# A change to a kernel

A Trainium2 kernel in raw Bass. Each change is traced through the code before it is run; then its result is given, and at the end why.

## The inputs

From the reference program:

~~~python
D_MODEL = 1024
BATCH = 1
SEQ = 512
DEPTH = 2
N_MIXERS = 2
MIX_WIDTH = D_MODEL
X_WIDTH = D_MODEL // 4
N_X_HEADS = 4
X_HEAD_DIM = X_WIDTH // N_X_HEADS
SEQ_MIX_WIDTH = MIX_WIDTH - X_WIDTH
LIN_HEAD_DIM = 128
N_LIN_HEADS = SEQ_MIX_WIDTH // LIN_HEAD_DIM
CONV_WIDTH = 4
CHUNK = 64
SB_HEAD_DIM = 64
N_SB_HEADS = SEQ_MIX_WIDTH // SB_HEAD_DIM
SB_BLOCK = 128
N_MEM = 256
D_FF = 4 * D_MODEL
EPS = 1e-6
N_A_LAYERS = (DEPTH + 1) // 2
N_B_LAYERS = DEPTH // 2
IN_A = 4 * SEQ_MIX_WIDTH + 2 * N_LIN_HEADS + X_WIDTH
IN_B = 3 * SEQ_MIX_WIDTH + X_WIDTH
DEPTH_2 = 1
HG_HEADS = 8
HG_DK = 128
HG_DV = D_MODEL // HG_HEADS
HG_KW = HG_HEADS * HG_DK
HG_VW = HG_HEADS * HG_DV
HG_CHUNK = 32
CONV_WIDTH_2 = D_MODEL
CONV_K = 31
IN_SIZES = (HG_KW, HG_KW, HG_VW, HG_VW, CONV_WIDTH_2, CONV_WIDTH_2, D_MODEL, D_MODEL)
IN_SPLITS = tuple(int(s) for s in np.cumsum(IN_SIZES)[:-1])
N_IN = sum(IN_SIZES)
PEER_HEADS = 8
PEER_NKEYS = 128
PEER_EXPERTS = PEER_NKEYS * PEER_NKEYS
def setup_inputs(seed=0):
    out = dict(first_inputs(seed))
    for name, value in second_inputs(seed + 1).items():
        if name != "x":
            out[name + "_2"] = value
    return out
def setup_inputs(seed=0):
    import zlib
    import numpy as np
    out = dict(_drawn_inputs(seed))
    spreads = {}
    factors = {'mem_norm': 3.521,
     'dt_bias_a': 8.0,
     'ada_b_2': 7.698,
     'norm1_g_2': 8.0,
     'lb_logits_2': 3.765,
     'hg_norm_g_2': 8.0,
     'conv_b_2': 64.0,
     'conv_ln_g_2': 64.0,
     'conv_ln_b_2': 64.0,
     'norm2_g_2': 40.023,
     'final_g_2': 7.812}
    for name, (base, spread) in spreads.items():
        noise = np.random.default_rng([zlib.crc32(name.encode()), seed]).standard_normal(out[name].shape)
        drawn = base * np.exp(spread * noise) if base else spread * noise
        out[name] = jnp.asarray(drawn.astype(out[name].dtype))
    for name, factor in factors.items():
        out[name] = (out[name] * factor).astype(out[name].dtype)
    return out
~~~

## The kernel

This version passes the check below. Parts that the changes do not touch are left out, as marked.

~~~python
from contextlib import ExitStack
import concourse.bass as bass
from concourse import mybir
F32 = mybir.dt.float32
F32R = mybir.dt.float32r
U32 = mybir.dt.uint32
ALU = mybir.AluOpType
ACT = mybir.ActivationFunctionType
AX_X = mybir.AxisListType.X
P = 128
SEQ = 512
D = 1024
DT = D // P
TT = SEQ // P
DEPTH = 2
XW = D // 4
# ... lines 17 to 29 left out
LEVELS = 7
HH = 8
CONV_B = 31
PH = 8
NKEY = 128
TOPK = 16
HP = 2 * PH
RING = 4
UNIT_K = 8
UNIT_N = 256
# ... lines 40 to 46 stand in the diff
class Unit:
    def __init__(self, u, src, cols, slot, load, before):
        self.u, self.src, self.cols = u, src, cols
        self.slot, self.load, self.before = slot, load, before
        self.then = None
def build(nc, a, out):
    ctx = ExitStack()
    with ctx:
        def sb(name, shape, dt=F32):
            return ctx.enter_context(nc.sbuf_tensor(name, shape, dt))
        def sem(name):
            return ctx.enter_context(nc.semaphore(name))
        ring = sb("weight_ring", [P, RING, UNIT_K * UNIT_N])
        X = sb("residual", [P, DT, SEQ])
        with nc.sbuf_tensor("split_normed", [P, DT, SEQ], F32R) as split_H:
            pass
        H = sb("normed", [P, DT, SEQ])
# ... lines 64 to 66 left out
        ARENA = 24960
        with nc.sbuf_tensor("split_arena", [P, ARENA], F32R) as split_arena:
            pass
        arena = sb("arena", [P, ARENA])
        ident = sb("ident", [P, P])
# ... lines 72 to 77 left out
        zeros = sb("zeros", [P, P])
        level_mask = sb("level_mask", [P, LEVELS, P])
# ... lines 80 to 92 left out
        memv = sb("mem_values", [P, DEPTH, 2, XW])
# ... lines 94 to 96 left out
        psum = [ctx.enter_context(nc.psum_tensor(f"bank{i}", [P, 512], F32)) for i in range(8)]
        voff = {}
        at = 0
        for name, n in VROWS:
            voff[name] = at
            at += n
        VN = at
        def vcol(name, i):
            return vec[:, voff[name] + i:voff[name] + i + 1]
        def region(off, tiles, width=SEQ):
# ... lines 107 to 112 stand in the diff
        s_mem = sem("mem_landed")
        s_vec = sem("vectors_landed")
        s_const = sem("constants_built")
# ... lines 116 to 118 left out
        count = {"aux": 0, "unit": 0}
        uses = [0] * 8
        units = []
        def aux(bank):
            count["aux"] += 1
            uses[bank] += 1
            return Tile(psum_full, count["aux"], bank, uses[bank])
        slot_units = [[] for _ in range(RING)]
        def unit(src, cols=UNIT_N, slots=RING):
            held = slot_units[len(units) % slots]
            u = Unit(len(units), src, cols, len(units) % slots, len(held) + 1, held[-1] if held else None)
            held.append(u)
            units.append(u)
            return u
# ... lines 133 to 138 stand in the diff
        ada_units, ada_tiles = [], []
        def follow(u):
# ... lines 141 to 146 left out
        def close_ada():
            first = ada_tiles[-1].end if ada_tiles else 0
# ... lines 149 to 151 left out
        def column_units(w, first, n, ada=False):
# ... lines 153 to 209 left out
        GH = 3
# ... lines 211 to 304 left out
        zga_units, zga_tiles = column_units(w2, Z_GA, D // UNIT_N)
        hg_sums = [aux(4 + h % 4) for h in range(HH)]
        ya_units, ya_tiles = column_units(a["w_a_2"][0], 0, D // UNIT_N)
        wo_units, wo_tiles = column_units(a["w_out_2"][0], 0, D // UNIT_N)
        split_units(ya_units + wo_units)
        norms.append(aux(4))
        key_turn = [aux(4 + i) for i in range(HP // 4)]
        SG = 2
        pq_units, pq_tiles, tok_turns, peer_scores = [], [], [], [[]]
        wq = k_major(a["peer_wq_2"][0])
# ... lines 315 to 321 stand in the diff
        peer_scores.append([aux(4 + i) for i in range(HP // 4)])
# ... lines 323 to 332 stand in the diff
        k_f = region(LH * SEQ, LH)
        v_f = region(2 * LH * SEQ, LH)
# ... lines 335 to 339 left out
        beta6 = arena[0:LH, A_SMALL:A_SMALL + SEQ]
        gc6 = arena[0:LH, A_SMALL + SEQ:A_SMALL + 2 * SEQ]
# ... lines 342 to 393 left out
        wide_lo = split_region(A2 + DT * SEQ, DT)
        wide_w = [split_arena[:, F2 + i * 2048:F2 + (i + 1) * 2048].rearrange("p (s n) -> p s n", n=1024) for i in range(2)]
# ... lines 396 to 411 stand in the diff
        part_u, part_f = rs[:, 0:NE].bitcast(U32), rs[:, NE:2 * NE]
# ... lines 413 to 427 stand in the diff
        rstd_ready = sem("rstd_ready")
        norm_out = sem("normed_ready")
# ... lines 430 to 479 left out
        gate2_ready = sem("output_gate_ready")
        s_keys = sem("keys_landed")
# ... lines 482 to 499 stand in the diff
            eng.wait_ge(t.sem, t.n)
        def have(eng, t):
            eng.wait_ge(bank_out[t.bank], t.use)
        def free(pe, t):
            if t.use > 1:
                pe.wait_ge(bank_out[t.bank], t.use - 1)
# ... lines 506 to 513 left out
            def link(self, ins):
                self.eng.wait_ge(self.s, self.mark(ins))
            def wait(self, n):
                self.eng.wait_ge(self.s, n)
        def bc_mid(ap, n):
            return ap.unsqueeze(1).to_broadcast([ap.shape[0], n, ap.shape[1]])
        def bc_last(ap, n):
            return ap.unsqueeze(2).to_broadcast([ap.shape[0], ap.shape[1], n])
# ... lines 522 to 536 left out
        for name, _ in VROWS:
# ... lines 538 to 540 left out
        for name, n in VROWS:
            r = 0
            while r < n:
                j, p0 = divmod(voff[name] + r, P)
# ... lines 545 to 550 stand in the diff
            sp.dma_start(x_rows, a["x"].rearrange("o (t p) d -> p (o t) d", p=P)).then_inc(s_x, 16)
            sp.dma_start(mem_rows, a["mem"].rearrange("o (t p) d -> p (o t) d", p=P)).then_inc(s_mem, 16)
            def load(u):
                if u.before:
                    sp.wait_ge(half_done, 2 * (u.before.u + 1))
                sp.dma_start(ring[:, u.slot, 0:u.src.shape[1] * u.cols].rearrange("p (k n) -> p k n", n=u.cols),
                             u.src).then_inc(landed[u.slot], 16)
            def load_mlp(l):
                up, down = k_major(a["w_up"][l]), k_major(a["w_down"][l])
                with sp.Fori(0, QUARTERS) as i:
                    for j, u in enumerate(mlps[l]["units"]):
                        src = (up[:, :, bass.ds(i * (4 * UNIT_N) + j * UNIT_N, UNIT_N)] if j < 4 else
                               down[:, bass.ds(i * QT, QT), (j - 4) * UNIT_N:(j - 3) * UNIT_N])
                        sp.wait_ge(half_done, i * 16 + 2 * (u.before.u + 1))
                        sp.dma_start(ring[:, u.slot, :].rearrange("p (k n) -> p k n", n=UNIT_N),
                                     src).then_inc(landed[u.slot], 16)
# ... lines 567 to 579 left out
            for n in range(TT):
                have(sp, out_turn[n][0])
                have(sp, out_turn[n][1])
                sp.dma_start(out[0, n * P:(n + 1) * P, :], h_tok[:, n, :]).then_inc(stored, 16)
            sp.wait_ge(stored, 16 * TT)
        @block.gpsimd
        def _(pool):
# ... lines 587 to 608 left out
            for u in ada_units:
                if u.layer == 0:
                    pool.wait_ge(landed[u.slot], 16 * u.load)
                    pool.tensor_tensor(raw(u), raw(u), bc_last(c_col[:], UNIT_N), ALU.mult).then_inc(mod_scaled, 1)
# ... lines 613 to 623 left out
            def split_half(u, h, w, waits, at):
                part = raw(u)[:, :, h * P:(h + 1) * P]
                hi, lo = [x[:, (u.split + h) % w[0].shape[1], :].rearrange("p (k n) -> p k n", n=P) for x in w]
                for s_, v in waits:
                    pool.wait_ge(s_, v)
                pool.tensor_tensor(hi, part, bc_mid(ones[:], DT), ALU.mult).then_inc(split_hi, 1)
                pool.wait_ge(split_hi, at)
                pool.tensor_tensor(lo, part, f32(hi), ALU.subtract).then_inc(split_ready, 1)
# ... lines 632 to 647 left out
            for h in range(HH):
                for lv in range(LEVELS):
                    half = 1 << lv
# ... lines 651 to 655 left out
                    mid = b[:, :, half - 1:half].to_broadcast([P, SEQ // (2 * half), half])
                    pool.tensor_tensor(dif[:, :, 0:half], mid, b[:, :, 0:half], ALU.subtract)
                    pool.tensor_tensor(dif[:, :, half:], b[:, :, half:], mid, ALU.subtract).then_inc(h_sub, 1)
# ... lines 659 to 662 left out
            for i, u in enumerate(ya_units + wo_units):
                for h in range(2):
                    t = hg[HH - 1]["o"]
# ... lines 666 to 699 stand in the diff
            def norm_sum(t, width=SEQ, sq=None):
                i = nrm[0]
                nrm[0] += 1
                free(pe, t)
                for k in range(DT):
                    pe.wait_ge(sq_ready, DT * i + k + 1)
                    m = pe.matmul(psum[t.bank][:, 0:width], ones[:], sq[:, k, :] if sq is not None else
# ... lines 707 to 709 left out
                    else:
                        m.then_inc(psum_full, 1)
            def block_of(u, k, c, n=P):
                return ring[:, u.slot, k * u.cols + c:k * u.cols + c + n]
            def project(us, tiles, rhs, width=SEQ, ready=None):
                for j, u in enumerate(us):
                    pe.wait_ge(landed[u.slot], 16 * u.load)
                    for h in range(2):
# ... lines 718 to 724 left out
                        m.then_inc(half_done, 1)
                    modulation(u.then)
            def modulation(u):
# ... lines 728 to 734 left out
                for h in range(2):
                    pe.matmul(psum[t.bank][:, c + h:c + h + 1], mod_part[u.layer][:, u.ada % 2, h * P:(h + 1) * P], ones[:, 0:1],
                              start=True, stop=True).then_inc(half_done, 1)
# ... lines 738 to 740 left out
            def turn(t, parts):
                free(pe, t)
                at = 0
# ... lines 744 to 747 left out
                m.then_inc(psum_full, 1)
            def cross_attention(l):
                c = cross[l]
                q, kk, vv = memq_of[l], memk[:, l], memv[:, l]
                def scores(x):
                    r = slice((x % 2) * XD, (x % 2) * XD + XD)
                    for b in range(2):
# ... lines 755 to 760 left out
                        m.then_inc(psum_full, 1)
# ... lines 762 to 764 left out
                for x in range(XH):
# ... lines 766 to 777 left out
                    m.then_inc(psum_full, 1)
# ... lines 779 to 783 left out
            def split_product(u, h, w, t, a_hi, a_lo, ready):
                hi, lo = [x[:, (u.split + h) % w[0].shape[1], :].rearrange("p (k n) -> p k n", n=P) for x in w]
# ... lines 786 to 850 left out
            for g, d in enumerate(delta):
                heads = range(g * GH, (g + 1) * GH)
# ... lines 853 to 1031 left out
            def hgrn_kv(h):
# ... lines 1033 to 1038 left out
                m.then_inc(psum_full, 1)
            def hgrn_out(h):
# ... lines 1041 to 1050 left out
                m.then_inc(psum_full, 1)
# ... lines 1052 to 1055 left out
            for h in range(HH):
                def gate(k):
                    u, t = zg_units[h // 2], zg_tiles[h]
                    if k == 0:
                        pe.wait_ge(landed[u.slot], 16 * u.load)
                        free(pe, t)
                    m = pe.matmul(psum[t.bank][:], block_of(u, k, (h % 2) * P), H[:, k, :], start=k == 0, stop=k == DT - 1)
                    if k == DT - 1:
                        m.then_inc(half_done, 1)
# ... lines 1065 to 1068 left out
                m.then_inc(psum_full, 1)
                if h:
                    hgrn_kv(h - 1)
                for lv in range(LEVELS):
# ... lines 1073 to 1079 left out
                    m.then_inc(psum_full, 1)
# ... lines 1081 to 1091 left out
            for us, tiles, hi, lo, base in ((ya_units, ya_tiles, split_H, mixed_lo, IN_MIXED),
                                            (wo_units, wo_tiles, merged_hi, merged_lo, IN_MERGED)):
                for j, t in enumerate(tiles):
# ... lines 1095 to 1097 left out
                    split_product(u, h, wide_w, t, hi, lo, lambda k: pe.wait_ge(in_split, base + k + 1) if j == 0 else None)
# ... lines 1099 to 1102 left out
            def key_scores(n, i):
                t = peer_scores[n][i]
                free(pe, t)
                for x in pq_tiles[4 * i:4 * i + 4]:
                    have(pe, x)
                for j in range(4):
                    m = pe.matmul(blk(psum[t.bank], j), blk(pq_f[:, 4 * i + j, :], n), blk(keys_t, 4 * i + j), start=True,
                                  stop=True)
# ... lines 1111 to 1117 stand in the diff
                        for i in range(2):
# ... lines 1119 to 1149 stand in the diff
                    for j in range(4):
                        if n == 0:
                            normed(4 * i + j)
                    turn(out_turn[n][i], [blk(H[:, 4 * i + j, :], n) for j in range(4)])
        @block.scalar
        def _(act):
# ... lines 1156 to 1163 left out
            def norm_scale(t, src, ready, width=SEQ, scale=1.0 / D, sq=None):
# ... lines 1165 to 1176 left out
                act.activation(rstd[:, 0, 0:width], rstd[:, 0, 0:width], ACT.Exp, scale=-0.5).then_inc(rstd_ready, 1)
            def head_scale(tiles, base, src, scale, ready=None, tail=None):
                def finish(i):
# ... lines 1180 to 1186 left out
                    act.activation(rstd[:, i % 2, :], rstd[:, i % 2, :], ACT.Exp, scale=-0.5).then_inc(hr_ready, 1)
# ... lines 1188 to 1194 left out
            def take(t, dst, func=ACT.Copy, width=SEQ, rows=slice(0, P)):
                full(act, t)
                act.activation(dst, psum[t.bank][rows, 0:width], func).then_inc(bank_out[t.bank], 1)
# ... lines 1198 to 1215 left out
            def mlp(l):
                m = mlps[l]
                for k in range(DT):
                    act.wait_ge(norm_out, DT * pre_mlp[l] + k + 1)
                    act.activation(in_hi[:, k, :], H[:, k, :], ACT.Copy).then_inc(in_high, 1)
# ... lines 1221 to 1338 left out
            for h in range(SH):
                if h + 1 < SH:
                    logs(h + 1)
                for j, t in enumerate(stick[h]["sum"]):
# ... lines 1343 to 1345 left out
                    act.activation(attn_f[:, TT * (h % 2) + j, j * P:], psum[t.bank][:, j * P:],
                                   ACT.Exp).then_inc(bank_out[t.bank], 1)
# ... lines 1348 to 1354 left out
            act.activation(lb[:], lb[:], ACT.Exp).then_inc(lb_exp, 1)
# ... lines 1356 to 1376 left out
            act.activation(rstd[:, 1, :], psum[ln_mean.bank][:], ACT.Copy, scale=1.0 / D).then_inc(bank_out[ln_mean.bank], 1)
# ... lines 1378 to 1389 left out
            for h in range(HH):
                e = hg[h]
                for lv in range(LEVELS):
                    act.wait_ge(h_sub, h * (LEVELS + 1) + lv + 1)
                    act.activation(h_dif[:, lv % 2, :], h_dif[:, lv % 2, :], ACT.Exp).then_inc(h_exp, 1)
# ... lines 1395 to 1400 left out
                act.activation(h_eb, hb_f[:, h, :], ACT.Exp).then_inc(h_tail, 1)
# ... lines 1402 to 1410 left out
            for k, t in enumerate(zga_tiles):
                take(t, zga_f[:, k, :], ACT.Sigmoid)
# ... lines 1413 to 1418 left out
                act.wait_ge(merged, k + 1)
                act.activation(merged_hi[:, k, :], sqb[:, k % 2, :], ACT.Copy).then_inc(in_high, 1)
# ... lines 1421 to 1427 stand in the diff
                    for n in range(TT):
# ... lines 1429 to 1447 stand in the diff
                take(out_turn[n][0], h_tok[:, n, 0:512])
        @block.vector
        def _(dve):
# ... lines 1451 to 1453 left out
            def take(t, dst, width=SEQ, rows=slice(0, P)):
                full(dve, t)
                dve.tensor_copy(dst, psum[t.bank][rows, 0:width]).then_inc(bank_out[t.bank], 1)
# ... lines 1457 to 1462 left out
            def normalize_split(gain, hi, lo, base):
                nrm[0] += 1
                dve.wait_ge(rstd_ready, nrm[0])
                for k in range(DT + 1):
# ... lines 1467 to 1469 left out
                    if k:
                        dve.wait_ge(in_high, base + k)
                        dve.tensor_tensor(lo[:, k - 1, :], H[:, k - 1, :], f32(hi[:, k - 1, :]), ALU.subtract).then_inc(
                            in_split, 1)
            def add_branch(gain):
# ... lines 1475 to 1477 left out
                for k in range(DT + 1):
# ... lines 1479 to 1481 left out
                    if k:
                        ch.wait(marks[k - 1])
                        dve.tensor_tensor(X[:, k - 1, :], X[:, k - 1, :], Y[:, k - 1, :], ALU.add).then_inc(x_ready, 1)
            def sum_modulation(u):
                if u.layer:
                    dve.wait_ge(landed[u.slot], 16 * u.load)
                    dve.tensor_tensor(raw(u), raw(u), bc_last(c_col[:], UNIT_N), ALU.mult).then_inc(mod_scaled, 1)
                dve.wait_ge(mod_scaled, u.ada + 1)
                if u.ada >= 2:
                    dve.wait_ge(half_done, 2 * (ada_units[u.ada - 2].u + 1))
                dve.tensor_reduce(mod_part[u.layer][:, u.ada % 2, :], raw(u).rearrange("p k n -> p n k"), AX_X,
                                  ALU.add).then_inc(mod_sum, 1)
            def keep_modulation(layer):
                t = ada_tiles[layer]
                full(dve, t)
                dve.tensor_tensor(ada[:].rearrange("p a k -> p (a k)")[:, t.first:t.end], psum[t.bank][:, 0:t.end - t.first],
                                  vec[:, voff["ada_b_2"] + t.first:voff["ada_b_2"] + t.end], ALU.add).then_inc(
                    bank_out[t.bank], 1)
            def mlp(l):
                m = mlps[l]
                ch.link(dve.memset(Y[:, :, :], 0.0))
                if l == 0:
                    dve.sem_inc(up_ready, 2)
                with dve.Fori(0, QUARTERS) as i:
# ... lines 1506 to 1511 left out
                    for k, t in enumerate(m["down_tiles"]):
                        dve.wait_ge(t.sem, i * 16 + t.n)
                        dve.tensor_tensor(Y[:, k, :], Y[:, k, :], psum[t.bank][:], ALU.add).then_inc(bank_out[t.bank], 1)
            def cross_attention(l):
                c = cross[l]
                for x in range(XH):
# ... lines 1518 to 1527 left out
                    dve.tensor_tensor(prob, prob, bc_last(soft[:, 3, :], NMEM), ALU.mult).then_inc(prob_ready, 1)
# ... lines 1529 to 1570 left out
            for lv in range(LEVELS):
# ... lines 1572 to 1574 left out
                s3, d3 = chunks(src), chunks(dst)
# ... lines 1576 to 1593 left out
            for g, d in enumerate(delta):
                heads = range(g * GH, (g + 1) * GH)
# ... lines 1596 to 1818 left out
            for h in range(HH):
# ... lines 1820 to 1825 left out
                dve.tensor_tensor(chunks(score), chunks(psum[t.bank]), bc_mid(ident[:], TT), ALU.mult).then_inc(
                    bank_out[t.bank], 1)
                def pairs(lv):
                    half = 1 << lv
# ... lines 1830 to 1838 left out
                    dve.tensor_tensor(v[0][:, :, half:], v[3][:, :, half:], v[1][:, :, half:], ALU.mult).then_inc(h_pairs, 1)
# ... lines 1840 to 1868 left out
            for k, t in enumerate(ya_tiles):
# ... lines 1870 to 1873 left out
                part = sqb[:, k % 2, :]
                dve.tensor_tensor(part, psum[t.bank][:], zga_f[:, k, :], ALU.mult).then_inc(bank_out[t.bank], 1)
                have(dve, t)
                dve.tensor_tensor(part, part, yb_f[:, k, :], ALU.add).then_inc(merged, 1)
# ... lines 1878 to 1880 left out
            for k, t in enumerate(wo_tiles):
                full(dve, t)
                dve.scalar_tensor_tensor(X[:, k, :], psum[t.bank][:], ada[:, 2, k:k + 1], X[:, k, :], ALU.mult,
                                         ALU.add).then_inc(bank_out[t.bank], 1)
            modulate(1)
            s3 = score_s.rearrange("p (i c) -> p i c", c=P)
            left_keys = work_a.rearrange("p (i c) -> p i c", c=P)
            left_sums = work_a.rearrange("p (h c) -> p h c", c=TOPK * TOPK)
            sums = work_b
            def best16(groups, val, idx, src, left):
                for lo in (0, 8):
                    cur = src if lo == 0 else left
# ... lines 1893 to 1917 stand in the diff
                hit4 = sums.rearrange("p (h k x) -> p h k x", k=TOPK, x=TOPK)
                for side, dst in ((0, e_first), (1, e_second)):
                    ch.link(dve.tensor_scalar(part_u[:, es], pos2, 4 if side == 0 else 15, None,
                                              ALU.logical_shift_right if side == 0 else ALU.bitwise_and))
                    ch.link(dve.tensor_copy(part_f[:, es], part_u[:, es]))
# ... lines 1923 to 1999 stand in the diff
                        k = 4 * i + j
# ... lines 2001 to 2006 stand in the diff
            normalize(X, H, lambda k: vcol("final_g_2", k))
            for n in range(TT):
                take(out_turn[n][1], h_tok[:, n, 512:1024])
_INS = ["x", "mem", "mem_norm", "norm_pre_mix", "norm_post_mix", "norm_pre_mlp", "norm_post_mlp", "w_in_a", "conv_w_a",
        "a_log_a", "dt_bias_a", "onorm_a", "w_in_b", "w_mem_kv", "w_out", "w_up", "w_down", "c_2", "ada_w_2", "ada_b_2",
        "norm1_g_2", "w_in_2", "lb_logits_2", "hg_norm_g_2", "w_a_2", "conv_w_2", "conv_b_2", "conv_ln_g_2",
        "conv_ln_b_2", "w_b_2", "w_out_2", "norm2_g_2", "peer_wq_2", "peer_keys_2", "peer_u_2", "peer_v_2", "final_g_2"]
def kernel(**inputs):
    import numpy as np
    import concourse.bacc as bacc
# ... lines 2017 to 2024 stand in the diff
    build(nc, aps, out)
    return run(nc, [arrays], core_ids=[0]).results[0]["out"]
~~~

## The check

Each version is built for the chip and then run in the instruction-level simulator with its race detector on. The run must end, and the outputs must be finite and agree with the reference within bounds. A version can fail by a data race, a semaphore race, a deadlock, NaN or inf, wrong values, a read of memory that it has not written, or a refusal by the build. The simulator fills memory that was never written with NaN and refuses most reads of bytes that still belong to an earlier tile.

## Change 1, to the kernel above

~~~diff
--- before.py
+++ after.py
@@ -40,7 +40,12 @@
 QUARTERS = 4
 QT = FF // P // QUARTERS
 HALVES = 4
-GATHER = 16
+GROUP = 4
+NE = PH * TOPK
+NROW = TT * NE
+NGRP = NROW // GROUP
+BLK_GRP = NE // GROUP
+EARLY = 64
 class Tile:
     def __init__(self, sem, n, bank, use):
         self.sem, self.n, self.bank, self.use = sem, n, bank, use
@@ -107,6 +112,7 @@
             return arena[:, off:off + tiles * width].rearrange("p (t n) -> p t n", n=width)
         landed = [sem(f"weights_landed{i}") for i in range(RING)]
         half_done = sem("half_unit_done")
+        row_done = sem("row_summed")
         psum_full = sem("psum_full")
         bank_out = [sem(f"bank_read{i}") for i in range(8)]
         s_x = sem("x_landed")
@@ -133,6 +139,9 @@
         def half_tile(u, half, bank):
             uses[bank] += 1
             return Tile(half_done, 2 * u.u + half + 1, bank, uses[bank])
+        def row_tile(n, bank):
+            uses[bank] += 1
+            return Tile(row_done, NE * (n + 1), bank, uses[bank])
         def k_major(w):
             return w.rearrange("(k p) n -> p k n", p=P)
         ADA_N = 6 * D // P
@@ -315,7 +324,7 @@
         for g in range(PH // SG):
             for j in range(SG * g, SG * (g + 1)):
                 pq_units.append(unit(wq[:, :, UNIT_N * j:UNIT_N * (j + 1)], slots=2))
-                pq_tiles += [half_tile(pq_units[-1], h, (2 * j + h) % 4) for h in range(2)]
+                pq_tiles += [half_tile(pq_units[-1], h, (2 * j + h) % 4 if g < 2 else 2 + h) for h in range(2)]
             if g == 0:
                 tok_turns = [[aux(2 * (n % 2) + i) for i in range(2)] for n in range(TT)]
             peer_scores[0].append(aux(4 + g))
@@ -323,10 +332,10 @@
         peer_back = []
         row_sums = []
         for n in range(TT):
-            row_sums.append([aux(i) for i in range(2)])
-            peer_back.append([aux(2 + i) for i in range(2)])
+            row_sums.append([row_tile(n, 2 * (n % 2) + i) for i in range(2)])
             if n + 2 < TT:
                 peer_scores.append([aux(4 + i) for i in range(HP // 4)])
+            peer_back.append([aux(2 * (n % 2) + i) for i in range(2)])
         norms.append(aux(4))
         out_turn = [[aux(2 * (n % 2) + i) for i in range(2)] for n in range(TT)]
         q_f = region(0, LH)
@@ -396,16 +405,16 @@
         mod_gain = sb("modulated_gain", [P, 2, DT])
         pq_f = region(0, HP)
         key_rows = arena[:, F2:F2 + HP * P].rearrange("p (i d) -> p i d", d=P)
-        rows = arena[:, HP * SEQ:HP * SEQ + GATHER * D].rearrange("p (s d) -> p s d", d=D)
+        h_flat = H[:, :, :].rearrange("p a n -> p (a n)")
+        row_slots = [arena[:, HP * SEQ + i * 2 * D:HP * SEQ + (i + 1) * 2 * D] for i in range(8)] + [
+            ring[:, 0, :], ring[:, 1, :], h_flat[:, 0:2 * D], h_flat[:, 2 * D:4 * D]]
         keys_t, score_s = ring[:, 2, :], ring[:, 3, :]
         work_a, work_b = [memk[:, i, :, :].rearrange("p t n -> p (t n)") for i in range(2)]
         h_tok = Y[:, :, :].rearrange("p a n -> p (a n)").rearrange("p (t d) -> p t d", d=D)
-        y_acc = H[:, :, :].rearrange("p a n -> p (a n)").rearrange("p (t d) -> p t d", d=D)
         tk = sqb[:, :, :].rearrange("p a n -> p (a n)")
         top_v = tk[:, 0:HP * TOPK].rearrange("p (i k) -> p i k", k=TOPK)
         top_i = tk[:, HP * TOPK:2 * HP * TOPK].bitcast(U32).rearrange("p (i k) -> p i k", k=TOPK)
         top_f = tk[:, 2 * HP * TOPK:3 * HP * TOPK].rearrange("p (i k) -> p i k", k=TOPK)
-        NE = PH * TOPK
         best = tk[:, 3 * HP * TOPK:3 * HP * TOPK + NE].rearrange("p (h k) -> p h k", k=TOPK)
         pos_u = tk[:, 3 * HP * TOPK + NE:3 * HP * TOPK + 2 * NE].bitcast(U32).rearrange("p (h k) -> p h k", k=TOPK)
         rs = rstd[:, :, :].rearrange("p a n -> p (a n)")
@@ -413,15 +422,12 @@
         e_first, e_second = rs[:, 2 * NE:3 * NE], rs[:, 3 * NE:4 * NE]
         gates = [rs[:, (4 + i) * NE:(5 + i) * NE] for i in range(2)]
         experts = [rs[:, (6 + i) * NE:(7 + i) * NE].bitcast(U32) for i in range(2)]
-        expert_w = sb("expert_weight", [P, NE])
         iota16 = sb("iota16", [P, TOPK])
         iota_i = sb("iota16_int", [P, TOPK], mybir.dt.int32)
-        row_ids = sb("row_ids", [P, 2, TOPK], U32)
-        dots = sb("dots", [P, TOPK])
-        row_w = sb("row_weights", [P, TOPK])
-        y_sum = y_acc[:, 2, :]
-        diag = y_acc[:, 3, :].rearrange("p (k c) -> p k c", c=P)
-        gate_pass = sb("gate_pass", [P, 1])
+        dots = sb("dots", [P, 4, GROUP])
+        row_act = sb("row_gelu", [P, 4, GROUP])
+        y_sum = memv[:, :, :, :].rearrange("p l t w -> p (l t w)")
+        diag = [sb("row_diagonals", [P, GROUP, P]), level_mask[:, 0:GROUP, :]]
         gate_sum = sb("gate_sum", [P, 2, PH])
         sq_ready = sem("square_ready")
         sq_used = sem("square_summed")
@@ -482,18 +488,11 @@
         id_ready = sem("expert_ids_ready")
         soft_in = sem("gate_logits_ready")
         soft_out = sem("gate_exp_ready")
-        row_landed = [sem(f"row_landed{i}") for i in range(GATHER)]
-        ids_copied = sem("row_ids_copied")
-        pass_done = sem("slots_passed")
-        row_free = sem("row_free")
-        odd_free = sem("odd_row_free")
+        row_landed = [sem(f"row_landed{i}") for i in range(len(row_slots))]
         diag_ready = sem("diagonals_ready")
-        dots_taken = sem("dots_kept")
-        w_copied = sem("expert_weights_copied")
-        act_in = sem("expert_dots_ready")
-        act_out = sem("expert_gelu_ready")
-        y_ready = sem("expert_sum_ready")
-        y_taken = sem("expert_sum_taken")
+        dot_ready = sem("row_dot_ready")
+        gelu_ready = sem("row_gelu_ready")
+        gate_norm = sem("gates_normalized")
         gates_act = sem("gate_logs_ready")
         tok_exp = sem("token_decay_ready")
         def full(eng, t):
@@ -545,6 +544,28 @@
                 m = min(n - r, P - p0)
                 row_parts.append((vec_rows[p0:p0 + m, j, :], row_src[name][r:r + m, :]))
                 r += m
+        slot_of, held, fill = [], [], []
+        holder = [None] * len(row_slots)
+        filled = [0] * len(row_slots)
+        for r in range(NROW):
+            s = r % 8 if r < EARLY else (r - EARLY) % len(row_slots)
+            slot_of.append(s)
+            held.append(holder[s])
+            holder[s] = r
+            filled[s] += 1
+            fill.append(filled[s])
+        search_at = {}
+        for g, at in ((1, 0), (2, 5), (3, 9)):
+            search_at[0, g] = (at, 2)
+        for g in range(PH // SG):
+            search_at[1, g] = (14 + 4 * g, 2)
+            for n in range(2, TT):
+                search_at[n, g] = (BLK_GRP * (n - 1) + 8 * g + 1, 1)
+        PIECES = 8
+        search_end = {k: at + PIECES // pace - 1 for k, (at, pace) in search_at.items()}
+        exp_after = {e + 1: k for k, e in search_end.items()}
+        scores_after = {13: 1, **{BLK_GRP * (n - 1): n for n in range(2, TT)}}
+        norm_after = {e + 3: k for k, e in search_end.items()}
         block = ctx.enter_context(nc.Block())
         @block.sync
         def _(sp):
@@ -666,34 +687,17 @@
                     split_half(u, h, wide_w, ((landed[u.slot], 16 * u.load),
                                               (bank_out[t.bank], t.use) if i == 0 else (half_done, 2 * u.u + h - 1)),
                                u.split + h + 1)
-            pool.memset(gate_pass[:], 0.0).then_inc(pass_done, 1)
-            phase = 0
-            for n in range(TT):
-                for table in (a["peer_u_2"][0], a["peer_v_2"][0]):
-                    if phase % 2 == 0 and n:
-                        pool.wait_ge(odd_free, PH + n * NE // 2)
-                    with pool.Fori(0, PH // 2) as i:
-                        pool.wait_ge(pass_done, i * 9 + (phase * 36 + 1))
-                        pool.wait_ge(id_ready, i + (n * (PH // 2) + 1))
-                        pool.tensor_tensor(gate_pass[:], zeros[:, 0:1], zeros[:, 0:1], ALU.add).then_inc(pass_done, 1)
-                        for half in range(2):
-                            ch2 = pool.tensor_copy(row_ids[:, half, :],
-                                                   experts[n % 2][:, bass.ds(i * (2 * TOPK) + half * TOPK, TOPK)])
-                            ch2.then_inc(ids_copied, 1)
-                            for k in range(TOPK):
-                                if k % 4 == 0:
-                                    if k == 0:
-                                        pool.wait_ge(ids_copied, i * 2 + (phase * PH + half + 1))
-                                    pool.wait_ge(row_free, i * (2 * TOPK) + (phase * NE + half * TOPK + k + 4))
-                                    if phase % 2:
-                                        pool.wait_ge(odd_free, i * TOPK + (n * NE // 2 + half * TOPK // 2 + k // 2 + 2))
-                                    pool.wait_ge(pass_done, i * 9 + (phase * 36 + half * 4 + k // 4 + 2))
-                                    pool.tensor_tensor(gate_pass[:], zeros[:, 0:1], zeros[:, 0:1], ALU.add).then_inc(
-                                        pass_done, 1)
-                                pool.indirect_dma_start(rows[:, k, :], None, table,
-                                                        bass.IndirectOffsetOnAxis(ap=row_ids[:, half, k:k + 1], axis=0)
-                                                        ).then_inc(row_landed[k], 16)
-                    phase += 1
+            for r in range(NROW):
+                n, c = divmod(r, NE)
+                if c % (SG * TOPK) == 0:
+                    pool.wait_ge(id_ready, n * (PH // SG) + c // (SG * TOPK) + 1)
+                if held[r] is not None:
+                    pool.wait_ge(row_done, held[r] + 1)
+                elif slot_of[r] >= 8:
+                    pool.wait_ge(half_done, 2 * (pq_units[-1].u + 1))
+                pool.indirect_dma_start(row_slots[slot_of[r]], None, a["peer_uv"],
+                                        bass.IndirectOffsetOnAxis(ap=experts[n % 2][:, c:c + 1], axis=0)
+                                        ).then_inc(row_landed[slot_of[r]], 16)
         @block.tensor
         def _(pe):
             nrm = [0]
@@ -1111,7 +1115,26 @@
                 m.then_inc(psum_full, 1)
             for t in key_turn:
                 have(pe, t)
-            for g in range(PH // SG):
+            def sum_rows(i):
+                n = i // BLK_GRP
+                pe.wait_ge(diag_ready, GROUP * (i + 1))
+                if i % BLK_GRP == 0:
+                    for t in row_sums[n]:
+                        free(pe, t)
+                for j in range(GROUP):
+                    r = GROUP * i + j
+                    for t, c in zip(row_sums[n], (0, 512)):
+                        m = pe.matmul(psum[t.bank][:], diag[i % 2][:, j, :], row_slots[slot_of[r]][:, D + c:D + c + 512],
+                                      start=r % NE == 0, stop=r % NE == NE - 1)
+                    m.then_inc(row_done, 1)
+            def query_tile(x):
+                u, h, t = pq_units[x // 2], x % 2, pq_tiles[x]
+                pe.wait_ge(landed[u.slot], 16 * u.load)
+                free(pe, t)
+                for k in range(DT):
+                    m = pe.matmul(psum[t.bank][:], block_of(u, k, h * P), H[:, k, :], start=k == 0, stop=k == DT - 1)
+                m.then_inc(half_done, 1)
+            for g in range(2):
                 project(pq_units[SG * g:SG * (g + 1)], pq_tiles[2 * SG * g:2 * SG * (g + 1)], H, ready=normed if g == 0 else None)
                 if g == 0:
                     for n in range(TT):
@@ -1119,31 +1142,24 @@
                             turn(tok_turns[n][i], [blk(H[:, 4 * i + j, :], n) for j in range(4)])
                 key_scores(0, g)
             pre[0] += 1
+            for i in range(2 * SG * 2):
+                sum_rows(i)
+                query_tile(2 * SG * 2 + i)
+                if i % (2 * SG) == 2 * SG - 1:
+                    key_scores(0, 2 + i // (2 * SG))
             for i in range(HP // 4):
                 key_scores(1, i)
-            pe.sem_inc(odd_free, PH)
             for n in range(TT):
-                for t in row_sums[n]:
-                    free(pe, t)
-                    pe.matmul(psum[t.bank][:], zeros[:], level_mask[:, 0:TT, :].rearrange("p l c -> p (l c)"), start=True, stop=False)
-                with pe.Fori(0, PH) as i:
-                    for k in range(1, TOPK, 2):
-                        if k == 1:
-                            pe.wait_ge(diag_ready, i + (n * PH + 1))
-                        pe.wait_ge(row_landed[k], i * 16 + 16 * ((2 * n + 1) * PH + 1))
-                        for t, c in zip(row_sums[n], (0, 512)):
-                            m = pe.matmul(psum[t.bank][:], diag[:, k // 2, :], rows[:, k, c:c + 512], start=False, stop=False)
-                        m.then_inc(odd_free, 1)
-                pe.wait_ge(y_ready, n + 1)
-                for t, c in zip(row_sums[n], (0, 512)):
-                    pe.matmul(psum[t.bank][:], ident[:], y_acc[:, 0, c:c + 512], start=False, stop=False)
-                    pe.matmul(psum[t.bank][:], ident[:], y_acc[:, 1, c:c + 512], start=False, stop=True).then_inc(psum_full, 1)
+                for i in range(max(BLK_GRP * n, 2 * SG * 2) + (n > 0), BLK_GRP * (n + 1)):
+                    sum_rows(i)
+                    if i % BLK_GRP == BLK_GRP // 2 and n + 2 < TT:
+                        for x in range(HP // 4):
+                            key_scores(n + 2, x)
+                if n + 1 < TT:
+                    sum_rows(BLK_GRP * (n + 1))
                 for i in range(2):
                     have(pe, row_sums[n][i])
                     turn(peer_back[n][i], [y_sum[:, (4 * i + j) * P:(4 * i + j + 1) * P] for j in range(4)])
-                if n + 2 < TT:
-                    for i in range(HP // 4):
-                        key_scores(n + 2, i)
             norm_sum(norms[5])
             for n in range(TT):
                 for i in range(2):
@@ -1421,7 +1437,11 @@
             norm_scale(norms[4], X, lambda eng, k: have(eng, wo_tiles[k]))
             for i, t in enumerate(key_turn):
                 take(t, keys_t[:, 512 * i:512 * (i + 1)])
-            for g in range(PH // SG):
+            def gate_exp(n, g):
+                es = slice(SG * g * TOPK, SG * (g + 1) * TOPK)
+                act.wait_ge(soft_in, n * (PH // SG) + g + 1)
+                act.activation(gates[n % 2][:, es], gates[n % 2][:, es], ACT.Exp).then_inc(soft_out, 1)
+            for g in range(2):
                 for i in range(2 * SG * g, 2 * SG * (g + 1)):
                     take(pq_tiles[i], pq_f[:, i, :])
                 if g == 0:
@@ -1429,19 +1449,33 @@
                         for i in range(2):
                             take(tok_turns[n][i], h_tok[:, n, 512 * i:512 * (i + 1)])
                 take(peer_scores[0][g], score_s[:, 512 * g:512 * (g + 1)])
-            for n in range(TT + 1):
-                if n:
-                    act.wait_ge(soft_in, 4 * n)
-                    act.activation(gates[(n - 1) % 2], gates[(n - 1) % 2], ACT.Exp).then_inc(soft_out, 1)
-                if 0 < n < TT:
-                    act.wait_ge(id_ready, 4 * n)
-                    for i, t in enumerate(peer_scores[n]):
-                        take(t, score_s[:, 512 * i:512 * (i + 1)])
-                if n:
-                    act.wait_ge(act_in, n)
-                    act.activation(expert_w[:], expert_w[:], ACT.Gelu).then_inc(act_out, 1)
-                    for i, t in enumerate(row_sums[n - 1]):
-                        take(t, y_sum[:, 512 * i:512 * (i + 1)])
+            gate_exp(0, 0)
+            for i in range(NGRP):
+                act.wait_ge(dot_ready, GROUP * (i + 1))
+                act.activation(row_act[:, i % 4, :], dots[:, i % 4, :], ACT.Gelu).then_inc(gelu_ready, 1)
+                if i < 4 * SG:
+                    x = 4 * SG + i
+                    take(pq_tiles[x], pq_f[:, x, :])
+                    if i % (2 * SG) == 2 * SG - 1:
+                        g = 2 + i // (2 * SG)
+                        take(peer_scores[0][g], score_s[:, 512 * g:512 * (g + 1)])
+                if i in exp_after:
+                    gate_exp(*exp_after[i])
+                if i in scores_after:
+                    n = scores_after[i]
+                    act.wait_ge(id_ready, n * (PH // SG))
+                    for x, t in enumerate(peer_scores[n]):
+                        take(t, score_s[:, 512 * x:512 * (x + 1)])
+                if i % BLK_GRP == 0 and i:
+                    for x, t in enumerate(row_sums[i // BLK_GRP - 1]):
+                        if x == 0 and i > BLK_GRP:
+                            for b in peer_back[i // BLK_GRP - 2]:
+                                full(act, b)
+                        take(t, y_sum[:, 512 * x:512 * (x + 1)])
+            for b in peer_back[TT - 2]:
+                full(act, b)
+            for x, t in enumerate(row_sums[TT - 1]):
+                take(t, y_sum[:, 512 * x:512 * (x + 1)])
             log_exp_table()
             norm_scale(norms[5], X, lambda eng, k: eng.wait_ge(x_ready, 4 * DT + 1))
             for n in range(TT):
@@ -1893,25 +1927,33 @@
                     for i in range(groups):
                         ch.mark(dve.max(val[:, i, lo:lo + 8], cur[:, i, :]))
                     m = ch.n
+                    if groups > 2:
+                        yield
                     for i in range(groups):
                         ch.wait(m - groups + 1 + i)
                         ch.mark(dve.max_index(idx[:, i, lo:lo + 8], val[:, i, lo:lo + 8], cur[:, i, :]))
                         if lo == 0:
                             ch.mark(dve.match_replace(left[:, i, :], val[:, i, lo:lo + 8], cur[:, i, :], -3.0e38))
                     ch.wait(ch.n)
+                    if groups > 2 and lo == 0:
+                        yield
             def search(n, g):
                 halves = slice(2 * SG * g, 2 * SG * (g + 1))
                 heads = slice(SG * g, SG * (g + 1))
                 es = slice(SG * g * TOPK, SG * (g + 1) * TOPK)
                 ne = SG * TOPK
-                best16(2 * SG, top_v[:, halves, :], top_i[:, halves, :], s3[:, halves, :], left_keys)
+                have(dve, peer_scores[n][g])
+                yield from best16(2 * SG, top_v[:, halves, :], top_i[:, halves, :], s3[:, halves, :], left_keys)
                 ch.link(dve.tensor_copy(top_f[:, halves, :], top_i[:, halves, :]))
                 pair = top_v[:, halves, :].rearrange("p (h s) k -> p h s k", s=2)
                 grid = [P, SG, TOPK, TOPK]
+                yield
                 ch.link(dve.tensor_tensor(sums.rearrange("p (h x y) -> p h x y", x=TOPK, y=TOPK),
                                           pair[:, :, 0, :].unsqueeze(3).to_broadcast(grid),
                                           pair[:, :, 1, :].unsqueeze(2).to_broadcast(grid), ALU.add))
-                best16(SG, best[:, heads, :], pos_u[:, heads, :], sums.rearrange("p (h c) -> p h c", c=TOPK * TOPK), left_sums)
+                yield from best16(SG, best[:, heads, :], pos_u[:, heads, :], sums.rearrange("p (h c) -> p h c", c=TOPK * TOPK),
+                                  left_sums)
+                yield
                 pos2 = pos_u[:, heads, :].rearrange("p h k -> p (h k)")
                 ids = top_f[:, halves, :].rearrange("p (h s) k -> p h s k", s=2)
                 hit = sums.rearrange("p (e x) -> p e x", x=TOPK)
@@ -1923,77 +1965,20 @@
                     ch.link(dve.tensor_tensor(hit, bc_mid(iota16[:], ne), bc_last(part_f[:, es], TOPK), ALU.is_equal))
                     ch.link(dve.tensor_tensor(hit4, hit4, ids[:, :, side, :].unsqueeze(2).to_broadcast(grid), ALU.mult))
                     ch.link(dve.tensor_reduce(dst[:, es], hit, AX_X, ALU.add))
+                    yield
                 ch.link(dve.scalar_tensor_tensor(e_first[:, es], e_first[:, es], float(NKEY), e_second[:, es], ALU.mult,
                                                  ALU.add))
                 dve.tensor_copy(experts[n % 2][:, es], e_first[:, es]).then_inc(id_ready, 1)
                 dve.tensor_tensor(gates[n % 2][:, es].rearrange("p (h k) -> p h k", k=TOPK), best[:, heads, :],
                                   best[:, heads, 0:1].to_broadcast([P, SG, TOPK]), ALU.subtract).then_inc(soft_in, 1)
-            for t in tok_turns[0] + tok_turns[1] + tok_turns[2] + tok_turns[3]:
-                have(dve, t)
-            dve.sem_inc(row_free, GATHER)
-            have(dve, peer_scores[0][0])
-            search(0, 0)
-            def row_dots(n, first, count):
-                phase = 2 * n
-                with dve.Fori(0, count) as i:
-                    dve.wait_ge(dots_taken, i + (n * PH + first + 1))
-                    for k in range(TOPK):
-                        dve.wait_ge(row_landed[k], i * 16 + 16 * (phase * PH + first + 1))
-                        dve.tensor_tensor_reduce(rows[:, k, :], rows[:, k, :], h_tok[:, n, :], 1.0, 0.0, ALU.mult, ALU.add,
-                                                 dots[:, k:k + 1]).then_inc(row_free, 1)
-                    dve.wait_ge(row_free, i * TOPK + (GATHER + phase * NE + (first + 1) * TOPK))
-                    dve.tensor_scalar(expert_w[:, bass.ds(i * TOPK + first * TOPK, TOPK)], dots[:], 1.0, None,
-                                      ALU.mult).then_inc(dots_taken, 1)
-            dve.sem_inc(dots_taken, 1)
-            for n in range(TT):
-                if n:
-                    row_dots(n, 0, PH)
-                else:
-                    at = 0
-                    for g in range(1, PH // SG):
-                        row_dots(n, at, SG * g - 1 - at)
-                        at = SG * g - 1
-                        have(dve, peer_scores[0][g])
-                        search(0, g)
-                    row_dots(n, at, PH - at)
-                dve.wait_ge(dots_taken, PH * (n + 1) + 1)
-                dve.sem_inc(act_in, 1)
-                g3 = gates[n % 2].rearrange("p (h k) -> p h k", k=TOPK)
-                dve.wait_ge(soft_out, n + 1)
-                ch.link(dve.tensor_reduce(gate_sum[:, 0, :], g3, AX_X, ALU.add))
-                ch.link(dve.reciprocal(gate_sum[:, 1, :], gate_sum[:, 0, :]))
-                ch.link(dve.tensor_tensor(g3, g3, bc_last(gate_sum[:, 1, :], TOPK), ALU.mult))
-                if n:
-                    for t in row_sums[n - 1]:
-                        have(dve, t)
-                ch.link(dve.memset(y_acc[:, 0:2, :], 0.0))
-                dve.wait_ge(act_out, n + 1)
-                ch.link(dve.tensor_tensor(expert_w[:], expert_w[:], gates[n % 2], ALU.mult))
-                phase = 2 * n + 1
-                for g in range(PH // SG):
-                    with dve.Fori(0, SG) as i:
-                        at = GATHER + phase * NE + g * SG * TOPK
-                        dve.wait_ge(row_free, i * TOPK + at)
-                        dve.tensor_scalar(row_w[:], expert_w[:, bass.ds(i * TOPK + g * SG * TOPK, TOPK)], 1.0, None,
-                                          ALU.mult).then_inc(w_copied, 1)
-                        dve.wait_ge(w_copied, i + (n * PH + g * SG + 1))
-                        dve.wait_ge(odd_free, i * (TOPK // 2) + (PH + (n * PH + g * SG) * TOPK // 2))
-                        dve.tensor_tensor(diag, bc_mid(ident[:], TOPK // 2),
-                                          bc_last(row_w[:].rearrange("p (k two) -> p k two", two=2)[:, :, 1], P),
-                                          ALU.mult).then_inc(diag_ready, 1)
-                        for k in range(0, TOPK, 2):
-                            dve.wait_ge(row_free, i * TOPK + (at + k - 2))
-                            dve.wait_ge(row_landed[k], i * 16 + 16 * (phase * PH + g * SG + 1))
-                            part = y_acc[:, k // 2 % 2, :]
-                            dve.scalar_tensor_tensor(part, rows[:, k, :], row_w[:, k:k + 1], part, ALU.mult, ALU.add).then_inc(
-                                row_free, 2)
-                    if n + 1 < TT:
-                        if g == 0:
-                            for t in peer_scores[n + 1]:
-                                have(dve, t)
-                        search(n + 1, g)
-                dve.wait_ge(row_free, GATHER + (phase + 1) * NE)
-                dve.sem_inc(y_ready, 1)
+            def normalize_gates(n, g):
+                heads = slice(SG * g, SG * (g + 1))
+                g3 = gates[n % 2].rearrange("p (h k) -> p h k", k=TOPK)[:, heads, :]
+                dve.wait_ge(soft_out, n * (PH // SG) + g + 1)
+                ch.link(dve.tensor_reduce(gate_sum[:, 0, heads], g3, AX_X, ALU.add))
+                ch.link(dve.reciprocal(gate_sum[:, 1, heads], gate_sum[:, 0, heads]))
+                ch.link(dve.tensor_tensor(g3, g3, bc_last(gate_sum[:, 1, heads], TOPK), ALU.mult))
+            def add_rows(n):
                 for i, t in enumerate(peer_back[n]):
                     full(dve, t)
                     for j in range(4):
@@ -2001,6 +1986,41 @@
                         m = dve.scalar_tensor_tensor(blk(X[:, k, :], n), blk(psum[t.bank], j), ada[:, 5, k:k + 1],
                                                      blk(X[:, k, :], n), ALU.mult, ALU.add)
                     m.then_inc(bank_out[t.bank], 1)
+            def diagonals(i):
+                n, c = divmod(GROUP * i, NE)
+                dve.wait_ge(gelu_ready, i + 1)
+                if i >= 2:
+                    dve.wait_ge(row_done, GROUP * (i - 1))
+                for j in range(GROUP):
+                    dve.tensor_scalar(diag[i % 2][:, j, :], ident[:], row_act[:, i % 4, j:j + 1],
+                                      gates[n % 2][:, c + j:c + j + 1], ALU.mult, ALU.mult).then_inc(diag_ready, 1)
+            for t in tok_turns[0] + tok_turns[1] + tok_turns[2] + tok_turns[3]:
+                have(dve, t)
+            for _ in search(0, 0):
+                pass
+            normalize_gates(0, 0)
+            walk = iter(())
+            for i in range(NGRP):
+                for j in range(GROUP):
+                    r = GROUP * i + j
+                    row = row_slots[slot_of[r]][:, 0:D]
+                    dve.wait_ge(row_landed[slot_of[r]], 16 * fill[r])
+                    dve.tensor_tensor_reduce(row, row, h_tok[:, r // NE, :], 1.0, 0.0, ALU.mult, ALU.add,
+                                             dots[:, i % 4, j:j + 1]).then_inc(dot_ready, 1)
+                    if j == 0 and i:
+                        diagonals(i - 1)
+                    if i in norm_after and j == 1:
+                        normalize_gates(*norm_after[i])
+                    if i % BLK_GRP == 2 and i > BLK_GRP and j == 1:
+                        add_rows(i // BLK_GRP - 1)
+                    for (n, g), (at, pace) in search_at.items():
+                        if at <= i <= search_end[n, g]:
+                            if i == at and j == 0:
+                                walk = search(n, g)
+                            if j % 2 == 1 and (pace == 2 or j == 1):
+                                next(walk, None)
+            diagonals(NGRP - 1)
+            add_rows(TT - 1)
             for t in peer_back[TT - 1]:
                 have(dve, t)
             dve.sem_inc(x_ready, 1)
@@ -2017,8 +2037,9 @@
     from concourse.bass_utils import run_bass_kernel_spmd as run
     nc = bacc.Bacc("TRN2", target_bir_lowering=False, num_devices=1)
     arrays, aps = {}, {}
-    for name in _INS:
-        arr = np.ascontiguousarray(inputs[name])
+    tables = {"peer_uv": np.concatenate([inputs["peer_u_2"][0], inputs["peer_v_2"][0]], axis=1)}
+    for name in [n for n in _INS if n not in ("peer_u_2", "peer_v_2")] + ["peer_uv"]:
+        arr = np.ascontiguousarray(tables[name] if name in tables else inputs[name])
         arrays["in_" + name] = arr
         aps[name] = nc.dram_tensor("in_" + name, arr.shape, F32, kind="ExternalInput").ap()
     out = nc.dram_tensor("out", (1, SEQ, D), F32, kind="ExternalOutput").ap()
~~~

### Trace

1. Hunks in order.
- Constants: GROUP=4, NE=128, NROW=512, NGRP=128, BLK_GRP=32, EARLY=64.
- `row_done` and `row_tile` are new. `pq_tiles` for g≥2 move to banks 2 and 3, `row_sums[n]` and `peer_back[n]` to banks 2(n%2)+i.
- `rows` becomes 12 slots of 2048 floats (8 arena, ring 0 and 1, two halves of H). `dots` and `row_act` are [P,4,4]. `y_sum` lies in `memv`, `diag` in a new tile and in `level_mask`. Several tiles and semaphores go.
- Schedule tables `slot_of`, `held`, `fill`, `search_at`, `exp_after`, `scores_after`, `norm_after` are new.
- Pool becomes 512 static gathers. PE gets `sum_rows` and `query_tile`, ACT a group loop, DVE a sliced `search` with `diagonals` and `add_rows`.
- The host concatenates u and v into `peer_uv`.

2. Shapes. Arena slots start at 8192 and end at 8192+8·2048=24576, below 24960 and equal to the old `rows` range. `ring[:,0,:]` holds 8·256=2048 floats. H holds 4096, split in two. `memv` has 2·2·256=1024 floats, enough for `y_sum`. The table is [16384,2048]: u is read at 0:D, v at `D + c`. These agree.

3. Space. Removed: 128+32+16+16+1=193 floats. Added: 16+16+512=544. Growth is 351 floats, 1404 bytes per partition. The total cannot be formed, since lines 64-66 and 80-92 are left out, so a small space risk stays open.

4. PSUM tickets. `aux` numbers must match PE issue order. Allocation: `peer_scores[0]`, `[1]`, then n=0: scores[2], back[0]; n=1: scores[3], back[1]; back[2]; back[3]; norms. PE issues key_scores(0,0..3), key_scores(1), key_scores(2) at group 16, back[0], key_scores(3) at group 48, back[1], back[2], back[3], norm. The orders match. `row_sums` uses `row_done` at 128(n+1), so it takes no aux number.

5. Bank uses. Bank 0: query 0, tok_turns 0 and 2, query 4, row_sums[0], back[0], row_sums[2], back[2]. Query tiles 8 to 15 use only banks 2 and 3 while row_sums[0] accumulates in 0 and 1, and scores use 4 to 7. Does the early `sum_rows(32)` meet a held bank? It uses 2 and 3, whose last users are tiles 14 and 15, taken by ACT at i=6 and 7. `sum_rows(64)` needs back[0] read, which `add_rows(0)` does at group 34. `sum_rows(96)` needs back[1], read at 66. `start=r % NE == 0` clears once per block, and no other group enters the bank meanwhile.

6. Slot reuse. r=0..7 fill slots 0..7 first, guarded by `id_ready`≥1. That follows `search(0,0)`, which follows the tok_turns and `peer_scores[0][0]`, hence the earlier arena work including key turns. r=8 waits row_done 1. r=64 takes slot 0 held by 56 and waits 57. r=72 takes slot 8, never held, and waits `half_done` for the last query unit. PE reads H and ring 0/1 only up to that matmul, and the Trainium skill's tensor engine page states that MATMULs start and complete in program order. r=76 takes slot 0, held by 64. r=511 takes slot 447%12=3, held by 499, and waits 500.

7. Can a refill pass the DVE dot? `row_done` for r needs `diag_ready`, which needs `gelu_ready`, which needs `dot_ready`. The chain closes it. PE has no wait on `row_landed`, but DVE waited on `16 * fill[r]` before that same chain. Each slot has its own semaphore with one gather in flight, which meets the DMA page's warning about sharing.

8. Search slices. For four groups `best16` yields three times; then come one before the sums, one after the second `best16` (two groups, no inner yields), and two in the side loop: 7 yields, so the eighth `next` finishes. Pace 2 gives 4 groups·2=8, pace 1 gives 8 groups. Ranges: 0-3, 5-8, 9-12, 14-17, 18-21, 22-25, 26-29, 33-40 … 57-64, 65-72 … 89-96. None overlap, so `walk` is never dropped unfinished. Interleaved `ch` marks only raise the count; `m` was captured before the yield.

9. Ids and gates in time? Row 32 needs id_ready 2, made in group 3, after row 15. Slots allow that. Block 0 group 1 diagonals begin with `diagonals(8)` at 9; its gates normalize at 6. The later ones are at 11 and 15, before 17 and 25. Block 1 starts at 33 with normalization at 20; its last is at 32. Block 2's last, search end 64, normalizes at 67, used from 89. Block 3's last normalizes at 99, used from 121. Each `gate_exp` is on ACT at end+1, before the DVE wait at end+3.

10. Overwrites. `search(2,0)` writes `experts[0]` and `gates[0]` at group 40. Gathers of block 0 all landed by group 31 and `diagonals(31)` ran at 32. Parity 1: block 1 ends before 72. Score storage: ACT at 13 waits id_ready 4 (made at 12), at 32 waits 8 (made at 29), at 64 waits 12 (made at 64, j=1). DVE reaches that last one without needing ACT's post-Gelu work of trip 64, and `search(3,0)` starts only at 65.

11. Rings. `dots[i%4]` is rewritten at i+4, after gelu_ready i+3 was seen in group i+3. `row_act[i%4]` is rewritten by ACT after dot_ready 4(i+5), which follows `diagonals(i)` in DVE's FIFO. `diag[i%2]` waits row_done 4(i-1), the end of `sum_rows(i-2)`.

12. Deadlock, early part. ACT trip i issues Gelu, then takes query tile 8+i; PE issues that query after `sum_rows(i)`; that needs `diagonals(i)`, which needs the Gelu already issued. Trip 3: `key_scores(0,2)` is taken by ACT, needed by DVE at 5. Trip 7: `key_scores(0,3)`, needed at 9. `key_scores(1)` frees banks whose scores are taken by then, and ACT takes it at 13 for search(1,0) at 14. `key_scores(2)` at PE 16 needs only ACT 13. No cycle.

13. Deadlock at a block edge. PE runs `sum_rows(32)`, then waits for ACT's take of row_sums[0]. ACT 32 needs dots of group 32, id_ready 8, scores 2 (PE 16) and row_done 128, all available. Back[0] then lets DVE pass `add_rows(0)` at 34. `diagonals(34)` in group 35 needs `sum_rows(32)`. Edges 64 and 96 repeat with back[0] and back[1] waited before `y_sum` is overwritten. At the end ACT waits back[2], takes row_sums[3], and PE turns it. Closed.

14. Removed waits. `row_free`, `odd_free`, `pass_done` and `ids_copied` served deleted buffers. `half_done` still gets one increment per query half. `query_tile` omits `modulation(u.then)`, but pq units come from plain `unit(...)`, whose `then` is None in the printed code. The final norm waits x_ready, raised after `have` on back[3], so `rstd`, `sqb` and H are free.

15. Operands. `tensor_scalar` takes two fp32 [P,1] pointers in SBUF. The index column is U32 from `experts`. Pool touches no PSUM. `level_mask` and `memv` have no printed later reader; some earlier ones are in left-out lines, before this phase in program order.

16. Forecast: no fault found. The riskiest new access is the gather into ring 0/1 and H at r=72, closed by `pool.wait_ge(half_done, 2 * (pq_units[-1].u + 1))`. The residual doubt is the 1404 bytes of growth and the left-out lines. The version should pass.

Verdict before the run: it passes the check (chance of passing: 85 in 100).

### Result

The version passed the check. It also gave the right result on a Trainium2 chip.

## Why change 1 passed

A near version deadlocked:

~~~text
DeadlockException: Deadlock detected!
simulate(): machine quiescent with 16 timeline(s) still parked — deadlock:
  core 0 I-10786: parked on SemWait { wait: SyncWait { sync_type: semaphore, id: 193, ant_name: Some("diagonals_ready"), wait_mode: sem_ge_imm, wait_value: Some(132), wait_reg: None }, receive_overhead_ns: 12 }
  core 0 I-13971: parked on SemWait { wait: SyncWait { sync_type: semaphore, id: 194, ant_name: Some("row_dot_ready"), wait_mode: sem_ge_imm, wait_value: Some(132), wait_reg: None }, receive_overhead_ns: 8 }
[cut]
~~~

From that version to this one:

~~~diff
--- before.py
+++ after.py
@@ -561,5 +561,5 @@
             search_at[1, g] = (14 + 4 * g, 2)
             for n in range(2, TT):
-                search_at[n, g] = (BLK_GRP * (n - 1) + 8 * g, 1)
+                search_at[n, g] = (BLK_GRP * (n - 1) + 8 * g + 1, 1)
         PIECES = 8
         search_end = {k: at + PIECES // pace - 1 for k, (at, pace) in search_at.items()}
~~~

The easiest place to break is the first group of block 1. ACT copies `peer_scores[2]` only in trip 32 (`scores_after`), after `act.wait_ge(dot_ready, GROUP * (i + 1))`, that is 132. The first slice of `search(2, 0)` begins with `have(dve, peer_scores[n][g])`, and this blocks DVE's in-order queue.

In the near version `BLK_GRP * (n - 1) + 8 * g` gives 32. After dot 130, at j = 1 of group 32, DVE waits for ACT's copy. ACT waits for `row_dot_ready` 132, which only DVE's rows j = 2 and 3 of that group raise. PE, in `sum_rows(32)`, waits for `diagonals_ready` 132, which `diagonals(32)` raises in group 33. Both printed waits carry these values. DVE's own wait is in the cut part, so its place is likely rather than shown.

With `+ 1` the search starts in group 33, when dot 132 is given. Trip 32's other needs before that copy are also met: `id_ready` 8 from group 29 and PE's score products from group 16. For n = 3, ACT trip 64 needs dot 260 and `id_ready` 12, both raised in group 64, before the search at 65.

The rule comes from the code and the message: a blocking wait in DVE's stream must not depend on dots issued later in that stream.

The trace in hindsight. The forecast was right. Steps 8 and 10 decided it: ranges "33-40 … 57-64, 65-72", and `search(3,0)` only at 65, after the ACT trip that copies its scores. The same question for `search(2,0)` at 33 against ACT trip 32 was never stated; for that trip step 13 lists ACT's needs.

Step 14 is false in "served deleted buffers": `row_free` and `odd_free` guarded `rows`, whose arena bytes live on as slots 0 to 7. Their replacement is `pool.wait_ge(row_done, held[r] + 1)`, which step 6 had tested.

The result settles the space doubt of step 3 (351 floats, 1404 bytes) and, for this run, the doubt in step 15 about uses of `level_mask` and `memv` in left-out lines.

To carry over. When a search is sliced into an engine's loop, check for each slice's first wait that the other engine's trip that meets it needs only counts already raised before the slice, at the first and every later block edge.
